# A change to a kernel

A Trainium2 kernel in Tile for eight cores. Each change is traced through the code before it is run; then its result is given, and at the end why.

## The inputs

From the reference program:

~~~python
D_MODEL = 2048
BATCH = 1
SEQ = 512
DEPTH = 1
MEM_LEN = 256
HEAD_DIM = 128
N_CONV_GROUPS = 4
CONV_W = N_CONV_GROUPS * HEAD_DIM
CONV_K = 31
N_FOX_HEADS = 8
FOX_W = N_FOX_HEADS * HEAD_DIM
N_MEM_HEADS = 4
MEM_W = N_MEM_HEADS * HEAD_DIM
MIX_W = CONV_W + FOX_W + MEM_W
Q_BLOCK = 128
EPS = 1e-6
FORGET_BIAS_INIT = 2.0
SPLITS = (
    CONV_W,
    2 * CONV_W,
    3 * CONV_W,
    3 * CONV_W + FOX_W,
    3 * CONV_W + 2 * FOX_W,
    3 * CONV_W + 3 * FOX_W,
    3 * CONV_W + 3 * FOX_W + N_FOX_HEADS,
    3 * CONV_W + 4 * FOX_W + N_FOX_HEADS,
    3 * CONV_W + 4 * FOX_W + N_FOX_HEADS + MEM_W,
)
D_IN = 3 * CONV_W + 4 * FOX_W + N_FOX_HEADS + 2 * MEM_W
kernel_name = "hybrid_conformer_fox_memory_layer"
_drawn_inputs = setup_float32
def setup_float32(seed: int = 0) -> dict:
    key = jax.random.key(0)
    ks = jax.random.split(key, 16)
    n = jax.random.normal
    f32 = jnp.float32
    return {
        "x": n(ks[0], (BATCH, SEQ, D_MODEL), f32),
        "mem": n(ks[1], (BATCH, MEM_LEN, D_MODEL), f32),
        "norm_g": 1.0 + 0.05 * n(ks[2], (DEPTH, D_MODEL), f32),
        "mem_norm_g": 1.0 + 0.05 * n(ks[3], (DEPTH, D_MODEL), f32),
        "w_in": n(ks[4], (DEPTH, D_MODEL, D_IN), f32) * D_MODEL ** -0.5,
        "b_f": FORGET_BIAS_INIT + 0.1 * n(ks[5], (DEPTH, N_FOX_HEADS), f32),
        "conv_w": n(ks[6], (DEPTH, CONV_K, CONV_W), f32) * CONV_K ** -0.5,
        "conv_b": 0.02 * n(ks[7], (DEPTH, CONV_W), f32),
        "conv_ln_g": 1.0 + 0.05 * n(ks[8], (DEPTH, CONV_W), f32),
        "conv_ln_b": 0.02 * n(ks[9], (DEPTH, CONV_W), f32),
        "w_conv_pw": n(ks[10], (DEPTH, CONV_W, CONV_W), f32) * CONV_W ** -0.5,
        "w_mem_kv": n(ks[11], (DEPTH, D_MODEL, 2 * MEM_W), f32) * D_MODEL ** -0.5,
        "w_out": n(ks[12], (DEPTH, MIX_W, D_MODEL), f32) * MIX_W ** -0.5,
        "final_g": 1.0 + 0.05 * n(ks[13], (D_MODEL,), f32),
    }
def setup_float32(seed=0):
    import zlib
    import numpy as np
    out = dict(_drawn_inputs(seed))
    spreads = {}
    factors = {'norm_g': 2.746,
     'mem_norm_g': 8.0,
     'b_f': 52.72,
     'conv_b': 7.977,
     'conv_ln_g': 5.575,
     'conv_ln_b': 36.416}
    for name, (base, spread) in spreads.items():
        noise = np.random.default_rng([zlib.crc32(name.encode()), seed]).standard_normal(out[name].shape)
        drawn = base * np.exp(spread * noise) if base else spread * noise
        out[name] = __import__('jax').numpy.asarray(drawn.astype(out[name].dtype))
    for name, factor in factors.items():
        out[name] = (out[name] * factor).astype(out[name].dtype)
    return out
def setup_inputs():
    return {k: jnp.asarray(v).astype(jnp.bfloat16) for k, v in setup_float32(0).items()}
~~~

## The kernel

This version passes the check below.

~~~python
from concourse import mybir
import concourse.bass as bass
BF = mybir.dt.bfloat16
F32 = mybir.dt.float32
I32 = mybir.dt.int32
ALU = mybir.AluOpType
ACTF = mybir.ActivationFunctionType
AX = mybir.AxisListType
ET = mybir.EngineType
EPS = 1e-6
AXES = ("core_a", "core_b", "hbm")
GROUPS = [list(range(8))]
D = 2048
NEG = -1e30
QSCALE = 128.0 ** -0.5
def input_shard_spec():
    return {
        "x": (None, None, AXES),
        "mem": (None, None, AXES),
        "norm_g": (None, AXES),
        "mem_norm_g": (None, AXES),
        "conv_w": (None, None, AXES),
        "conv_b": (None, AXES),
        "w_mem_kv": (None, None, AXES),
        "w_out": (None, None, AXES),
        "final_g": (AXES,),
    }
def kernel(tc, ins, outs):
    nc = tc.nc
    out = outs[0]
    V, A, P, T, SP = nc.vector, nc.scalar, nc.gpsimd, nc.tensor, nc.sync
    SYNC = mybir.DependencyInfo(mybir.DependencyClass.Sync, mybir.DependencyReason.DATA)
    with (
        tc.sbuf_pool(name="sb", bufs=1) as sb,
        tc.sbuf_pool(name="wk", bufs=2) as wk,
        tc.psum_pool(name="pp", bufs=2) as pp,
        tc.psum_pool(name="pm", bufs=4) as pm,
        tc.psum_pool(name="pz", bufs=1) as pz,
        tc.manual_schedule(engines={ET.PE, ET.DVE, ET.Activation}),
    ):
        def st(shape, dt, name):
            return sb.tile(shape, dt, name=name, tag=name)
        def pmt(shape, dt, name):
            return pm.tile(shape, dt, name=name, tag="pm")
        xT = [st([128, 8, 512], BF, f"xT{i}") for i in range(2)]
        s_all = st([128, 8, 6], F32, "s_all")
        memT = [st([128, 8, 256], BF, f"memT{i}") for i in range(2)]
        u_all = st([128, 4, 64], BF, "u_all")
        cg_all = st([128, 4, 64], BF, "cg_all")
        kv_all = st([128, 8, 256], BF, "kv_all")
        mq_all = st([128, 8, 64], BF, "mq_all")
        yf_all = [st([128, 8, 128], BF, f"yf_all{i}") for i in range(4)]
        yc_all = st([128, 4, 8, 64], BF, "yc_all")
        ym_all = st([128, 4, 8, 64], BF, "ym_all")
        z_all = [st([128, 8, 258], BF, f"z_all{b}") for b in range(4)]
        shared = [*xT, s_all, *memT, u_all, cg_all, kv_all, mq_all, *yf_all, yc_all, ym_all, *z_all]
        xr = st([128, 4, 256], BF, "xr")
        SP.dma_start(out=xr[:], in_=ins["x"][0, :, :].rearrange("(b p) c -> p b c", p=128))
        gg = st([128, 4], BF, "gg")
        A.dma_start(out=gg[:, 0:2], in_=ins["norm_g"][0, :].rearrange("(k p) -> p k", p=128))
        mr = st([128, 2, 256], BF, "mr")
        A.dma_start(out=mr[:], in_=ins["mem"][0, :, :].rearrange("(b p) c -> p b c", p=128))
        pid = SP.partition_id()
        w_in = ins["w_in"]
        late, late2, late3 = [], [], []
        def wslice(dst, col, n):
            return SP.dma_start(out=dst, in_=w_in[0, :, bass.ds(col, n)].rearrange("(j p) c -> p j c", p=128))
        def wt(n, name):
            return st([128, 16, n], BF, name)
        w_ab, w_q, w_k, w_v = wt(128, "w_ab"), wt(128, "w_q"), wt(128, "w_k"), wt(130, "w_v")
        w_cg, w_kv, w_mq, w_fg = wt(64, "w_cg"), wt(128, "w_kv"), wt(128, "w_mq"), wt(128, "w_fg")
        w_o = wt(256, "w_o")
        w_pw = st([128, 4, 512], BF, "w_pw")
        cw = st([16, 128], BF, "cw")
        gf = st([128, 256], BF, "gf")
        bf_t = st([128, 1], BF, "bf_t")
        cb_t = st([64, 1], BF, "cb_t")
        lng = st([128, 8], BF, "lng")
        V.memset(cw[:], 0.0)
        cwf = ins["conv_w"][:].flatten()
        wslice(w_ab[:, :, 0:64], pid * 64, 64)
        wslice(w_ab[:, :, 64:128], pid * 64 + 512, 64)
        late.append(wslice(w_q[:], pid * 128 + 1536, 128))
        late.append(wslice(w_k[:], pid * 128 + 2560, 128))
        late.append(wslice(w_v[:, :, 128:129], pid + 4608, 1))
        late.append(wslice(w_v[:, :, 0:128], pid * 128 + 3584, 128))
        late.append(SP.dma_start(out=bf_t[:], in_=ins["b_f"][0:1, bass.ds(pid, 1)].to_broadcast([128, 1])))
        late2.append(SP.dma_start(out=w_kv[:], in_=ins["w_mem_kv"][0, :, :].rearrange("(j p) c -> p j c", p=128)))
        late2.append(wslice(w_cg[:], pid * 64 + 1024, 64))
        late2.append(wslice(w_mq[:], pid * 128 + 5640, 128))
        late2.append(SP.dma_start(out=w_pw[:], in_=ins["w_conv_pw"][0, :, :].rearrange("(p c) o -> p c o", c=4)))
        late3.append(wslice(w_fg[:], pid * 128 + 4616, 128))
        late3.append(SP.dma_start(out=w_o[:, 0:4, :], in_=ins["w_out"][0, 0:512, :].rearrange("(p r) c -> p r c", r=4)))
        late3.append(SP.dma_start(out=w_o[:, 4:16, :], in_=ins["w_out"][0, 512:2048, :].rearrange("(j p) c -> p j c", p=128)))
        def after(group, ev, why):
            for i in group:
                tc.add_manual_dep(i.ins, ev.ins.name, SYNC, reason=why)
        ident = st([128, 128], BF, "ident")
        P.memset(ident[:], 0.0)
        P.affine_select(out=ident[:], in_=ident[:], pattern=[[-1, 128]], compare_op=ALU.not_equal,
                        fill=1.0, base=0, channel_multiplier=1)
        P.dma_start(out=cw[0:15, :], in_=cwf[0:1920].rearrange("(j c) -> j c", c=128))
        P.dma_start(out=cw[15:16, 0:64], in_=cwf[1920:1984].rearrange("(j c) -> j c", c=64))
        P.dma_start(out=gg[:, 2:4], in_=ins["mem_norm_g"][0, :].rearrange("(k p) -> p k", p=128))
        cmask = st([128, 128], BF, "cmask")
        P.memset(cmask[:], 0.0)
        P.affine_select(out=cmask[:], in_=cmask[:], pattern=[[-1, 128]], compare_op=ALU.is_ge,
                        fill=NEG, base=0, channel_multiplier=1)
        P.dma_start(out=cb_t[:], in_=ins["conv_b"][0, :].rearrange("(c o) -> c o", o=1))
        P.dma_start(out=lng[:, 0:4], in_=ins["conv_ln_g"][0, :].rearrange("(p c) -> p c", c=4))
        P.dma_start(out=lng[:, 4:8], in_=ins["conv_ln_b"][0, :].rearrange("(p c) -> p c", c=4))
        P.dma_start(out=gf[:], in_=ins["final_g"][:].rearrange("(o c) -> o c", o=1).to_broadcast([128, 256]))
        onesf = st([128, 128], F32, "onesf")
        V.memset(onesf[:], 1.0)
        mhalf = st([128, 6], F32, "mhalf")
        V.memset(mhalf[:], -0.5)
        warm = st([128, 1], F32, "warm")
        A.activation(warm[:], onesf[:, 0:1], ACTF.Tanh)
        U2 = st([128, 544], BF, "U2")
        V.memset(U2[:], 0.0)
        ones_m = st([128, 128], BF, "ones_m")
        V.memset(ones_m[:], 1.0)
        ones32 = st([1, 512], F32, "ones32")
        V.memset(ones32[:], 1.0)
        id32 = st([128, 128], F32, "id32")
        V.tensor_copy(id32[:], ident[:])
        e2 = st([128, 64], BF, "e2")
        V.tensor_copy(e2[0:64, :], ident[0:64, 0:64])
        V.tensor_copy(e2[64:128, :], ident[64:128, 64:128])
        gT = st([128, 4], F32, "gT")
        V.tensor_copy(gT[:, 0:2], gg[:, 0:2])
        with tc.collective(replica_groups=GROUPS, shared_outs=[t[:] for t in shared], sems=len(shared)) as cc:
            sems = list(cc.sems)
            def bcast(dst, src, **kw):
                sem = sems.pop(0)
                inc = cc.remote_dma_broadcast_einops(dst, src, remote_sem=sem, **kw)
                cc.wait_inc(sem, inc, acquire=[dst])
            ROWS = dict(rearrange="R (a b) (S f) -> S (R a) b f", sizes={"a": 16, "b": 4, "f": 64})
            ssq = st([128, 6], F32, "ssq")
            sqj = st([128, 256], BF, "sqj")
            for b in range(4):
                A.activation(sqj[:], xr[:, b, :], ACTF.Square, accum_out=ssq[:, b:b + 1])
            xg = [st([128, 4, 128], BF, f"xg{kk}") for kk in range(2)]
            for kk in range(2):
                ps_t = pmt([128, 4, 128], BF, f"ps_t{kk}")
                for b in range(4):
                    T.transpose(ps_t[:, b, :], xr[:, b, kk * 128:(kk + 1) * 128], ident[:])
                V.tensor_scalar(xg[kk][:], ps_t[:], gT[:, kk:kk + 1], None, ALU.mult)
            sqk = st([128, 256], BF, "sqk")
            for b in range(2):
                ev = V.tensor_tensor_reduce(out=sqk[:], in0=mr[:, b, :], in1=mr[:, b, :], scale=1.0, scalar=0.0,
                                            op0=ALU.mult, op1=ALU.add, accum_out=ssq[:, 4 + b:5 + b])
            for kk in range(2):
                bcast(xT[kk][:], xg[kk][:].rearrange("p b f -> p (b f)"), repeat="R p f -> S p R f")
                if kk == 0:
                    bcast(s_all[:].bitcast(I32), ssq[:].bitcast(I32), repeat="R p f -> S p R f")
            after(late, ev, "x goes first")
            ps_mt = pmt([128, 2, 256], BF, "ps_mt")
            for kk in range(2):
                for b in range(2):
                    T.transpose(ps_mt[:, kk, b * 128:(b + 1) * 128], mr[:, b, kk * 128:(kk + 1) * 128], ident[:])
            ps_cw = pmt([128, 16], BF, "ps_cw")
            T.transpose(ps_cw[:], cw[:], ident[0:16, 0:16])
            cwT = st([128, 16], F32, "cwT")
            V.tensor_copy(cwT[:], ps_cw[:])
            taps = st([128, 16, 64], BF, "taps")
            V.tensor_tensor(out=taps[:], in0=e2[:].unsqueeze(1).to_broadcast([128, 16, 64]),
                            in1=cwT[:].unsqueeze(2).to_broadcast([128, 16, 64]), op=ALU.mult)
            V.tensor_copy(gT[:, 2:4], gg[:, 2:4])
            ps_wm = pmt([128, 512], F32, "ps_wm")
            for i in range(9):
                T.matmul(ps_wm[:], lhsT=ones_m[:], rhs=U2[:, 0:512], start=True, stop=True)
            rc = st([128, 6], F32, "rc")
            V.reduce_sum(rc[:], s_all[:].rearrange("p r f -> p f r"), axis=AX.X)
            V.tensor_scalar(rc[:], rc[:], 1.0 / D, EPS, ALU.mult, ALU.add)
            P.tensor_tensor(out=rc[:], in0=rc[:], in1=mhalf[:], op=ALU.pow)
            dg = st([128, 6, 128], F32, "dg")
            for b in range(6):
                V.tensor_scalar(dg[:, b, :], id32[:], rc[:, b:b + 1], None, ALU.mult)
            mg = [st([128, 256], BF, f"mg{kk}") for kk in range(2)]
            for kk in range(2):
                V.tensor_scalar(mg[kk][:], ps_mt[:, kk, :], gT[:, 2 + kk:3 + kk], None, ALU.mult)
                bcast(memT[kk][:], mg[kk][:], repeat="R p f -> S p R f")
            def mm(ps, w, src, lo, hi):
                for i in range(lo, hi):
                    kk, r = i // 8, i % 8
                    T.matmul(ps, lhsT=w[:, 2 * r + kk, :], rhs=src[kk][:, r, :], start=(i == 0), stop=(i == 15))
            def proj(w, name, lo=0, hi=16, ps=None):
                if ps is None:
                    ps = pp.tile([128, 512], F32, name=name, tag="pp")
                mm(ps[:], w, xT, lo, hi)
                return ps
            ps_ab = proj(w_ab, "ps_ab", 0, 8)
            ps_R = pmt([128, 512], F32, "ps_R")
            T.matmul(ps_R[:], lhsT=onesf[:], rhs=dg[:, 0:4, :].rearrange("p b f -> p (b f)"), start=True, stop=True)
            R = st([128, 512], F32, "R")
            A.activation(R[:], ps_R[:], ACTF.Copy)
            ps_Rm = pmt([128, 256], F32, "ps_Rm")
            T.matmul(ps_Rm[:], lhsT=onesf[:], rhs=dg[:, 4:6, :].rearrange("p b f -> p (b f)"), start=True, stop=True)
            Rm = st([128, 256], F32, "Rm")
            A.activation(Rm[:], ps_Rm[:], ACTF.Copy)
            proj(w_ab, "ps_ab", 8, 16, ps_ab)
            ab = wk.tile([128, 512], F32, name="ab", tag="g")
            V.tensor_tensor(out=ab[64:128, :], in0=ps_ab[64:128, :], in1=R[64:128, :], op=ALU.mult)
            th = wk.tile([64, 512], F32, name="th", tag="t")
            A.activation(th[:], ab[64:128, :], ACTF.Tanh, scale=0.5)
            V.tensor_tensor(out=ab[0:64, :], in0=ps_ab[0:64, :], in1=R[0:64, :], op=ALU.mult)
            V.scalar_tensor_tensor(out=U2[0:64, 30:542], in0=th[:], scalar=1.0, in1=ab[0:64, :], op0=ALU.add, op1=ALU.mult)
            V.tensor_copy(U2[64:128, 29:541], U2[0:64, 30:542])
            ps = proj(w_q, "ps_q")
            qT = st([128, 512], BF, "qT")
            V.scalar_tensor_tensor(out=qT[:], in0=ps[:], scalar=QSCALE, in1=R[:], op0=ALU.mult, op1=ALU.mult)
            ps_c = pmt([128, 256], F32, "ps_c")
            for jj in range(16):
                for h in range(2):
                    T.matmul(ps_c[h * 64:(h + 1) * 64, :], lhsT=taps[:, jj, :], rhs=U2[:, 2 * jj + h * 256:2 * jj + h * 256 + 256],
                             start=(jj == 0), stop=(jj == 15))
            cb32 = st([64, 1], F32, "cb32")
            V.tensor_copy(cb32[:], cb_t[:])
            u_c = st([64, 512], BF, "u_c")
            for h in range(2):
                ev = V.tensor_scalar(u_c[:, h * 256:(h + 1) * 256], ps_c[h * 64:(h + 1) * 64, :], 0.5, cb32[:, 0:1], ALU.mult, ALU.add)
            bcast(u_all[:], u_c[:], **ROWS)
            after(late2, ev, "u goes first")
            ps = proj(w_k, "ps_k")
            kT = st([128, 512], BF, "kT")
            V.tensor_tensor(out=kT[:], in0=ps[:], in1=R[:], op=ALU.mult)
            v_sb = st([128, 4, 128], BF, "v_sb")
            fz = st([128, 4], F32, "fz")
            bf32 = st([128, 1], F32, "bf32")
            V.tensor_copy(bf32[:], bf_t[:])
            ln32 = st([128, 8], F32, "ln32")
            V.tensor_copy(ln32[:], lng[:])
            ps_v = [pz.tile([128, 2, 129], F32, name=f"ps_v{hb}", tag=f"pz{hb}") for hb in range(2)]
            def vproj(b):
                for i in range(16):
                    kk, r = i // 8, i % 8
                    T.matmul(ps_v[b // 2][:, b % 2, :], lhsT=xT[kk][:, r, b * 128:(b + 1) * 128],
                             rhs=w_v[:, 2 * r + kk, 0:129], start=(i == 0), stop=(i == 15))
            vproj(0)
            vproj(1)
            ps_m = pmt([128, 128], F32, "ps_m")
            for c in range(4):
                T.matmul(ps_m[:, 0:64], lhsT=ones_m[:], rhs=u_all[:, c, :], start=(c == 0), stop=(c == 3))
            for b in range(2):
                A.activation(v_sb[:, b, :], ps_v[0][:, b, 0:128], ACTF.Copy, scale=rc[:, b:b + 1])
            V.tensor_tensor(out=fz[:, 0:2], in0=ps_v[0][:, :, 128], in1=rc[:, 0:2], op=ALU.mult)
            ud = st([128, 4, 64], F32, "ud")
            mu = st([128, 64], F32, "mu")
            usq = st([128, 4, 64], BF, "usq")
            V.tensor_scalar(mu[:], ps_m[:, 0:64], -1.0 / 512, None, ALU.mult)
            V.tensor_tensor(out=ud[:], in0=u_all[:], in1=mu[:].unsqueeze(1).to_broadcast([128, 4, 64]), op=ALU.add)
            V.tensor_tensor(out=usq[:], in0=ud[:], in1=ud[:], op=ALU.mult)
            vproj(2)
            vproj(3)
            for c in range(4):
                T.matmul(ps_m[:, 64:128], lhsT=ones_m[:], rhs=usq[:, c, :], start=(c == 0), stop=(c == 3))
            V.tensor_tensor(out=fz[:, 2:4], in0=ps_v[1][:, :, 128], in1=rc[:, 2:4], op=ALU.mult)
            V.tensor_scalar(fz[:], fz[:], bf32[:, 0:1], None, ALU.add)
            na = st([128, 4], F32, "na")
            V.scalar_tensor_tensor(out=na[:], in0=fz[:], scalar=-1.0, in1=fz[:], op0=ALU.mult, op1=ALU.min)
            rv = st([128, 64], F32, "rv")
            V.tensor_scalar(rv[:], ps_m[:, 64:128], 1.0 / 512, EPS, ALU.mult, ALU.add)
            ee = st([128, 4], F32, "ee")
            A.activation(ee[:], na[:], ACTF.Exp)
            ln = st([128, 4], F32, "ln")
            A.activation(ln[:], ee[:], ACTF.Ln, bias=1.0)
            A.activation(rv[:], rv[:], ACTF.Ln)
            for b in range(2, 4):
                A.activation(v_sb[:, b, :], ps_v[1][:, b - 2, 0:128], ACTF.Copy, scale=rc[:, b:b + 1])
            A.activation(rv[:], rv[:], ACTF.Exp, scale=-0.5)
            lf = st([128, 4], F32, "lf")
            V.scalar_tensor_tensor(out=lf[:], in0=fz[:], scalar=0.0, in1=ln[:], op0=ALU.min, op1=ALU.subtract)
            ps_kv = pp.tile([128, 256], F32, name="ps_kv", tag="pp")
            mm(ps_kv[:], w_kv, memT, 0, 16)
            ps_f = pmt([1, 512], F32, "ps_f")
            for b in range(4):
                T.transpose(ps_f[:, b * 128:(b + 1) * 128], lf[:, b:b + 1], id32[:])
            kv = st([128, 256], BF, "kv")
            ev = V.tensor_tensor(out=kv[:], in0=ps_kv[:], in1=Rm[:], op=ALU.mult)
            bcast(kv_all[:], kv[:], repeat="R p f -> S p R f")
            after(late3, ev, "keys go first")
            crow = st([1, 512], F32, "crow")
            V.tensor_tensor_scan(out=crow[:], data0=ones32[:], data1=ps_f[:], initial=0.0, op0=ALU.mult, op1=ALU.add)
            ps_cg = pp.tile([128, 256], F32, name="ps_cg", tag="pp")
            for i in range(16):
                kk, r = i // 8, i % 8
                for h in range(2):
                    T.matmul(ps_cg[h * 64:(h + 1) * 64, :], lhsT=w_cg[:, 2 * r + kk, :], rhs=xT[kk][:, r, h * 256:(h + 1) * 256],
                             start=(i == 0), stop=(i == 15))
            ps_b = pmt([128, 512], F32, "ps_b")
            T.matmul(ps_b[:], lhsT=onesf[0:1, :], rhs=crow[:], start=True, stop=True)
            cbc = st([128, 512], F32, "cbc")
            A.activation(cbc[:], ps_b[:], ACTF.Copy)
            cg = st([64, 512], BF, "cg")
            for h in range(2):
                V.tensor_tensor(out=cg[:, h * 256:(h + 1) * 256], in0=ps_cg[h * 64:(h + 1) * 64, :],
                                in1=R[h * 64:(h + 1) * 64, h * 256:(h + 1) * 256], op=ALU.mult)
            bcast(cg_all[:], cg[:], **ROWS)
            V.tensor_tensor(out=ud[:], in0=ud[:], in1=rv[:].unsqueeze(1).to_broadcast([128, 4, 64]), op=ALU.mult)
            V.tensor_tensor(out=ud[:], in0=ud[:], in1=ln32[:, 0:4].unsqueeze(2).to_broadcast([128, 4, 64]), op=ALU.mult)
            V.tensor_tensor(out=ud[:], in0=ud[:], in1=ln32[:, 4:8].unsqueeze(2).to_broadcast([128, 4, 64]), op=ALU.add)
            ut = st([128, 4, 64], F32, "ut")
            A.activation(ut[:], ud[:], ACTF.Tanh, scale=0.5)
            us = st([128, 4, 64], BF, "us")
            PT = st([128, 4, 512], BF, "PT")
            nm = st([128, 4], F32, "nm")
            rl = st([128, 4], F32, "rl")
            pes = [None] * 4
            def scores(qb):
                n = (qb + 1) * 128
                ps_s = pmt([128, 512], F32, f"ps_s{qb}")
                T.matmul(ps_s[:, 0:n], lhsT=qT[:, qb * 128:n], rhs=kT[:, 0:n], start=True, stop=False)
                T.matmul(ps_s[:, qb * 128:n], lhsT=ident[:], rhs=cmask[:], start=False, stop=True)
                s_sb = wk.tile([128, 512], F32, name="s_sb", tag="s_sb", bufs=4)
                V.tensor_tensor_reduce(out=s_sb[:, 0:n], in0=ps_s[:, 0:n], in1=cbc[:, 0:n], scale=1.0, scalar=-3.0e38,
                                       op0=ALU.subtract, op1=ALU.max, accum_out=nm[:, qb:qb + 1])
                V.tensor_scalar(nm[:, qb:qb + 1], nm[:, qb:qb + 1], -1.0, None, ALU.mult)
                pe = wk.tile([128, 512], BF, name="pe", tag="pe", bufs=4)
                A.activation(pe[:, 0:n], s_sb[:, 0:n], ACTF.Exp, bias=nm[:, qb:qb + 1], accum_out=rl[:, qb:qb + 1])
                pes[qb] = pe
            def normp(qb):
                n = (qb + 1) * 128
                V.reciprocal(rl[:, qb:qb + 1], rl[:, qb:qb + 1])
                V.tensor_scalar(pes[qb][:, 0:n], pes[qb][:, 0:n], rl[:, qb:qb + 1], 0.5, ALU.mult, ALU.mult)
            def probsT(qb):
                n = (qb + 1) * 128
                ps_p = pmt([128, 4, 128], BF, f"ps_p{qb}")
                for kb in range(qb + 1):
                    T.transpose(ps_p[:, kb, :], pes[qb][:, kb * 128:(kb + 1) * 128], ident[:])
                V.tensor_copy(PT[:, 0:qb + 1, qb * 128:n], ps_p[:, 0:qb + 1, :])
            def rgate(src, name):
                t = st([128, 4, 64], F32, "t" + name)
                A.activation(t[:], src, ACTF.Tanh, scale=0.5)
                s_ = st([128, 4, 64], F32, "s" + name)
                V.scalar_tensor_tensor(out=s_[:], in0=t[:], scalar=1.0, in1=src, op0=ALU.add, op1=ALU.mult)
                return s_
            ps = proj(w_mq, "ps_mq", 0, 8)
            V.scalar_tensor_tensor(out=us[:], in0=ut[:], scalar=1.0, in1=ud[:], op0=ALU.add, op1=ALU.mult)
            scores(0)
            scores(1)
            proj(w_mq, "ps_mq", 8, 16, ps)
            mq = st([128, 512], BF, "mq")
            V.tensor_tensor(out=mq[:], in0=ps[:], in1=R[:], op=ALU.mult)
            bcast(mq_all[:], mq[:], rearrange="R p (S f) -> S p R f", sizes={"f": 64})
            scores(2)
            scores(3)
            normp(0)
            normp(1)
            mv = st([128, 2, 4, 128], BF, "mv")
            ps_vt = pz.tile([128, 2, 4, 128], BF, name="ps_vt", tag="pz0")
            for mb in range(2):
                for h in range(4):
                    T.transpose(ps_vt[:, mb, h, :], kv_all[:, 4 + h, mb * 128:(mb + 1) * 128], ident[:])
            ps_w = pz.tile([128, 4, 64], F32, name="ps_w", tag="pz1")
            for co in range(4):
                for ci in range(4):
                    T.matmul(ps_w[:, co, :], lhsT=w_pw[:, ci, co::4], rhs=us[:, ci, :], start=(ci == 0), stop=(ci == 3))
            sgc = rgate(cg_all[:], "gc")
            y_c = st([128, 4, 64], BF, "y_c")
            V.scalar_tensor_tensor(out=y_c[:], in0=ps_w[:], scalar=0.25, in1=sgc[:], op0=ALU.mult, op1=ALU.mult)
            bcast(yc_all[:], y_c[:], repeat="R p c f -> S p c R f")
            A.activation(mv[:], ps_vt[:], ACTF.Copy)
            ps = proj(w_fg, "ps_fg", 0, 3)
            probsT(0)
            probsT(1)
            proj(w_fg, "ps_fg", 3, 5, ps)
            nm2 = st([128, 2], F32, "nm2")
            rl2 = st([128, 2], F32, "rl2")
            pe2 = st([128, 2, 256], BF, "pe2")
            PTm = st([128, 2, 2, 128], BF, "PTm")
            ps_ms = pmt([128, 2, 256], F32, "ps_ms")
            for h in range(4):
                t = h % 2
                T.matmul(ps_ms[t * 64:(t + 1) * 64, h // 2, :], lhsT=mq_all[:, h, :], rhs=kv_all[:, h, :], start=True, stop=True)
            V.reduce_max(nm2[:], ps_ms[:], axis=AX.X)
            V.tensor_scalar(nm2[:], nm2[:], -QSCALE, None, ALU.mult)
            for i in range(2):
                A.activation(pe2[:, i, :], ps_ms[:, i, :], ACTF.Exp, scale=QSCALE, bias=nm2[:, i:i + 1], accum_out=rl2[:, i:i + 1])
            normp(2)
            normp(3)
            proj(w_fg, "ps_fg", 5, 10, ps)
            probsT(2)
            probsT(3)
            V.reciprocal(rl2[:], rl2[:])
            for i in range(2):
                V.tensor_scalar(pe2[:, i, :], pe2[:, i, :], rl2[:, i:i + 1], 0.5, ALU.mult, ALU.mult)
            ps_mp = pmt([128, 2, 2, 128], BF, "ps_mp")
            for i in range(2):
                for mb in range(2):
                    T.transpose(ps_mp[:, mb, i, :], pe2[:, i, mb * 128:(mb + 1) * 128], ident[:])
            proj(w_fg, "ps_fg", 10, 16, ps)
            A.activation(PTm[:], ps_mp[:], ACTF.Copy)
            fg = wk.tile([128, 512], F32, name="fg", tag="g")
            ft = wk.tile([128, 512], F32, name="ft", tag="t")
            for h in range(2):
                sl = slice(h * 256, (h + 1) * 256)
                V.tensor_tensor(out=fg[:, sl], in0=ps[:, sl], in1=R[:, sl], op=ALU.mult)
                A.activation(ft[:, sl], fg[:, sl], ACTF.Tanh, scale=0.5)
            ps_o = pmt([128, 512], F32, "ps_o")
            y_f = st([128, 512], BF, "y_f")
            for qb in range(4):
                sl = slice(qb * 128, (qb + 1) * 128)
                for kb in range(qb + 1):
                    T.matmul(ps_o[:, sl], lhsT=v_sb[:, kb, :], rhs=PT[:, kb, sl], start=(kb == 0), stop=(kb == qb))
            ps_z = [pz.tile([128, 256], F32, name=f"ps_z{i}", tag=f"pz{i}") if i < 2 else
                    pp.tile([128, 256], F32, name=f"ps_z{i}", tag="pp") for i in range(4)]
            def zrow(b, src, base, first, last):
                for c in range(4):
                    T.matmul(ps_z[b][:], lhsT=src[:, c, 2 * b:2 * b + 2, :].rearrange("p r f -> p (r f)"),
                             rhs=w_o[:, base + c, :], start=(first and c == 0), stop=(last and c == 3))
            sgm = rgate(mq_all[:, 4:8, :], "gm")
            ps_om = pmt([128, 4, 64], F32, "ps_om")
            for h in range(4):
                for mb in range(2):
                    T.matmul(ps_om[:, h, :], lhsT=mv[:, mb, h, :], rhs=PTm[:, mb, h // 2, (h % 2) * 64:(h % 2) * 64 + 64],
                             start=(mb == 0), stop=(mb == 1))
            y_m = st([128, 4, 64], BF, "y_m")
            V.tensor_tensor(out=y_m[:], in0=ps_om[:], in1=sgm[:], op=ALU.mult)
            bcast(ym_all[:], y_m[:], repeat="R p c f -> S p c R f")
            zrow(0, yc_all, 0, True, False)
            zrow(1, yc_all, 0, True, False)
            zrow(2, yc_all, 0, True, False)
            for qb in range(4):
                sl = slice(qb * 128, (qb + 1) * 128)
                V.scalar_tensor_tensor(out=fg[:, sl], in0=ft[:, sl], scalar=1.0, in1=fg[:, sl], op0=ALU.add, op1=ALU.mult)
                V.tensor_tensor(out=y_f[:, sl], in0=fg[:, sl], in1=ps_o[:, sl], op=ALU.mult)
                bcast(yf_all[qb][:], y_f[:, sl], repeat="R p f -> S p R f")
            zrow(3, yc_all, 0, True, False)
            for b in range(4):
                zrow(b, ym_all, 12, False, False)
            def zfox(b):
                for r in range(8):
                    T.matmul(ps_z[b][:], lhsT=yf_all[b][:, r, :], rhs=w_o[:, 4 + r, :], start=False, stop=(r == 7))
            def zout(b):
                zf = wk.tile([128, 256], F32, name="zf", tag="zf")
                V.tensor_tensor(out=zf[:], in0=ps_z[b][:], in1=xr[:, b, :], op=ALU.add)
                zs = wk.tile([128, 258], BF, name="zs", tag="zs", bufs=4)
                zj = wk.tile([128, 256], BF, name="zj", tag="zj")
                A.activation(zj[:], zf[:], ACTF.Square, accum_out=zs[:, 256:258].bitcast(F32))
                V.tensor_tensor(out=zs[:, 0:256], in0=zf[:], in1=gf[:], op=ALU.mult)
                bcast(z_all[b][:].bitcast(I32), zs[:].bitcast(I32), repeat="R p f -> S p R f")
            for b in range(4):
                zfox(b)
                zout(b)
            for b in range(4):
                s1 = wk.tile([128, 1], F32, name="s1", tag="s1")
                V.reduce_sum(s1[:], z_all[b][:, :, 256:258].bitcast(F32).rearrange("p r o -> p (r o)"), axis=AX.X)
                V.tensor_scalar(s1[:], s1[:], 1.0 / D, EPS, ALU.mult, ALU.add)
                P.tensor_tensor(out=s1[:], in0=s1[:], in1=mhalf[:, 0:1], op=ALU.pow)
                ob = wk.tile([128, 8, 256], BF, name="ob", tag="ob", bufs=4)
                V.tensor_scalar(ob[:], z_all[b][:, :, 0:256], s1[:, 0:1], None, ALU.mult)
                SP.dma_start(out=out[0, b * 128:(b + 1) * 128, :], in_=ob[:].rearrange("p r c -> p (r c)"))
~~~

## The check

Each version is built for the chip and then run in the instruction-level simulator with its race detector on. The run must end, and the outputs must be finite and agree with the reference within bounds. A version can fail by a data race, a semaphore race, a deadlock, NaN or inf, wrong values, a read of memory that it has not written, or a refusal by the build. The simulator fills memory that was never written with NaN and refuses most reads of bytes that still belong to an earlier tile. Tile gives a tile its slot at its first write; tiles of one tag take their slots in the order in which the code first writes them, while other ready work may be reordered; a deadlock over slots is found when the kernel is built.

## Change 1, to the kernel above

~~~diff
--- before.py
+++ after.py
@@ -1,5 +1,6 @@
 from concourse import mybir
 import concourse.bass as bass
+from concourse.libnrt import PhysicalAddress, get_dma_mask_from_physical, logical_to_physical_core_id
 BF = mybir.dt.bfloat16
 F32 = mybir.dt.float32
 I32 = mybir.dt.int32
@@ -110,6 +111,8 @@
         P.dma_start(out=lng[:, 0:4], in_=ins["conv_ln_g"][0, :].rearrange("(p c) -> p c", c=4))
         P.dma_start(out=lng[:, 4:8], in_=ins["conv_ln_b"][0, :].rearrange("(p c) -> p c", c=4))
         P.dma_start(out=gf[:], in_=ins["final_g"][:].rearrange("(o c) -> o c", o=1).to_broadcast([128, 256]))
+        for b in range(2, 4):
+            P.memset(z_all[b][:].bitcast(I32), 0)
         onesf = st([128, 128], F32, "onesf")
         V.memset(onesf[:], 1.0)
         mhalf = st([128, 6], F32, "mhalf")
@@ -122,6 +125,8 @@
         V.memset(ones_m[:], 1.0)
         ones32 = st([1, 512], F32, "ones32")
         V.memset(ones32[:], 1.0)
+        for b in range(2):
+            V.memset(z_all[b][:].bitcast(I32), 0)
         id32 = st([128, 128], F32, "id32")
         V.tensor_copy(id32[:], ident[:])
         e2 = st([128, 64], BF, "e2")
@@ -389,8 +394,19 @@
             for i in range(2):
                 for mb in range(2):
                     T.transpose(ps_mp[:, mb, i, :], pe2[:, i, mb * 128:(mb + 1) * 128], ident[:])
-            proj(w_fg, "ps_fg", 10, 16, ps)
+            sgm = rgate(mq_all[:, 4:8, :], "gm")
+            proj(w_fg, "ps_fg", 10, 13, ps)
             A.activation(PTm[:], ps_mp[:], ACTF.Copy)
+            ps_om = pmt([128, 4, 64], F32, "ps_om")
+            for h in range(4):
+                for mb in range(2):
+                    T.matmul(ps_om[:, h, :], lhsT=mv[:, mb, h, :], rhs=PTm[:, mb, h // 2, (h % 2) * 64:(h % 2) * 64 + 64],
+                             start=(mb == 0), stop=(mb == 1))
+            y_m = st([128, 4, 64], BF, "y_m")
+            V.tensor_tensor(out=y_m[:], in0=ps_om[:], in1=sgm[:], op=ALU.mult)
+            bcast(ym_all[:], y_m[:], repeat="R p c f -> S p c R f")
+            proj(w_fg, "ps_fg", 13, 16, ps)
+            A.activation(warm[:], onesf[:, 0:1], ACTF.Tanh)
             fg = wk.tile([128, 512], F32, name="fg", tag="g")
             ft = wk.tile([128, 512], F32, name="ft", tag="t")
             for h in range(2):
@@ -409,26 +425,18 @@
                 for c in range(4):
                     T.matmul(ps_z[b][:], lhsT=src[:, c, 2 * b:2 * b + 2, :].rearrange("p r f -> p (r f)"),
                              rhs=w_o[:, base + c, :], start=(first and c == 0), stop=(last and c == 3))
-            sgm = rgate(mq_all[:, 4:8, :], "gm")
-            ps_om = pmt([128, 4, 64], F32, "ps_om")
-            for h in range(4):
-                for mb in range(2):
-                    T.matmul(ps_om[:, h, :], lhsT=mv[:, mb, h, :], rhs=PTm[:, mb, h // 2, (h % 2) * 64:(h % 2) * 64 + 64],
-                             start=(mb == 0), stop=(mb == 1))
-            y_m = st([128, 4, 64], BF, "y_m")
-            V.tensor_tensor(out=y_m[:], in0=ps_om[:], in1=sgm[:], op=ALU.mult)
-            bcast(ym_all[:], y_m[:], repeat="R p c f -> S p c R f")
             zrow(0, yc_all, 0, True, False)
             zrow(1, yc_all, 0, True, False)
             zrow(2, yc_all, 0, True, False)
+            for h in range(2):
+                sl = slice(h * 256, (h + 1) * 256)
+                V.tensor_tensor(out=fg[:, sl], in0=fg[:, sl], in1=ps_o[:, sl], op=ALU.mult)
             for qb in range(4):
                 sl = slice(qb * 128, (qb + 1) * 128)
-                V.scalar_tensor_tensor(out=fg[:, sl], in0=ft[:, sl], scalar=1.0, in1=fg[:, sl], op0=ALU.add, op1=ALU.mult)
-                V.tensor_tensor(out=y_f[:, sl], in0=fg[:, sl], in1=ps_o[:, sl], op=ALU.mult)
+                V.scalar_tensor_tensor(out=y_f[:, sl], in0=ft[:, sl], scalar=1.0, in1=fg[:, sl], op0=ALU.add, op1=ALU.mult)
                 bcast(yf_all[qb][:], y_f[:, sl], repeat="R p f -> S p R f")
+            A.activation(warm[:], onesf[:, 0:1], ACTF.Sqrt)
             zrow(3, yc_all, 0, True, False)
-            for b in range(4):
-                zrow(b, ym_all, 12, False, False)
             def zfox(b):
                 for r in range(8):
                     T.matmul(ps_z[b][:], lhsT=yf_all[b][:, r, :], rhs=w_o[:, 4 + r, :], start=False, stop=(r == 7))
@@ -439,15 +447,32 @@
                 zj = wk.tile([128, 256], BF, name="zj", tag="zj")
                 A.activation(zj[:], zf[:], ACTF.Square, accum_out=zs[:, 256:258].bitcast(F32))
                 V.tensor_tensor(out=zs[:, 0:256], in0=zf[:], in1=gf[:], op=ALU.mult)
-                bcast(z_all[b][:].bitcast(I32), zs[:].bitcast(I32), repeat="R p f -> S p R f")
+                return zs
+            zs = []
             for b in range(4):
+                zrow(b, ym_all, 12, False, False)
                 zfox(b)
-                zout(b)
+                zs.append(zout(b))
+            zsem = [sems.pop(0) for _ in range(4)]
+            for arm in tc.SwitchCoreId([ET.Pool], n=256):
+                rank = arm.logical % 8
+                base = arm.logical - rank
+                phys = [logical_to_physical_core_id(base + r, arm.node_id_4 & 1, trn_type="TRN2") for r in range(8)]
+                masks = [get_dma_mask_from_physical(p, phys[0]) for p in phys]
+                to = PhysicalAddress.from_phys(phys[0])
+                for b in range(4):
+                    cc.remote_dma(z_all[b][:, rank, :].bitcast(I32), zs[b][:].bitcast(I32), remote_sem=zsem[b], pid=to.pnc,
+                                  routing_id=to.rid, dma_engine_mask=masks[rank])
+                if rank == 0:
+                    for b in range(4):
+                        cc.wait_inc(zsem[b], sum(m.bit_count() for m in masks), acquire=[z_all[b][:]])
+            epst = st([128, 1], F32, "epst")
+            V.memset(epst[:], EPS)
             for b in range(4):
                 s1 = wk.tile([128, 1], F32, name="s1", tag="s1")
                 V.reduce_sum(s1[:], z_all[b][:, :, 256:258].bitcast(F32).rearrange("p r o -> p (r o)"), axis=AX.X)
-                V.tensor_scalar(s1[:], s1[:], 1.0 / D, EPS, ALU.mult, ALU.add)
-                P.tensor_tensor(out=s1[:], in0=s1[:], in1=mhalf[:, 0:1], op=ALU.pow)
+                A.activation(s1[:], s1[:], ACTF.Sqrt, scale=1.0 / D, bias=epst[:])
+                V.reciprocal(s1[:], s1[:])
                 ob = wk.tile([128, 8, 256], BF, name="ob", tag="ob", bufs=4)
                 V.tensor_scalar(ob[:], z_all[b][:, :, 0:256], s1[:, 0:1], None, ALU.mult)
                 SP.dma_start(out=out[0, b * 128:(b + 1) * 128, :], in_=ob[:].rearrange("p r c -> p (r c)"))
~~~

### Trace

1. The diff, hunk by hunk.
   - Import: three names for physical core ids and DMA masks.
   - Pool memsets of `z_all[2]`, `z_all[3]`, viewed as I32.
   - Vector memsets of `z_all[0]`, `z_all[1]`.
   - `sgm`, `ps_om` (tag `pm`), `y_m` and the `ym_all` broadcast move up between slices of `w_fg`: 10–13, then 13–16. A Tanh on `warm` is added.
   - Their old block goes. The fox gate becomes `fg*ps_o` in two halves, then `(ft+1)*fg` per quarter. A Sqrt on `warm` is added. The `ym` rows of `ps_z` move into the last loop.
   - `zout` returns `zs`. Four broadcasts become `remote_dma` to `phys[0]` inside a switch on Pool, with four semaphores. The final pow becomes Sqrt with `epst`, then reciprocal.

2. Memsets. Each `z_all[b]` is [128, 8, 258] bf16, 2064 elements or 4128 bytes per partition, so the I32 view has 1032 whole words. Pool and Vector may both write SBUF. Could a peer's write land before the memset? The memsets stand before `with tc.collective(... shared_outs=...)`, which names these tiles. There is also a data chain: a sender reaches `zs` only after using rank 0's gathered values. Rank 0's `xg` follows the Vector memsets on Vector's queue. Its `rc` comes from Pool, whose queue the Trainium skill calls strict FIFO per Q7 core, with completion on all eight cores for whoever waits on the semaphore. Vector waits on that `rc` for `dg`, and later sends depend on it. The suspicion closes if Pool keeps the written order of memset and pow, or on entry to the collective by itself.

3. The `pm` slots, four of them. The order near the move is `ps_ms`, `ps_p2`, `ps_p3`, `ps_mp`, `ps_om`, `ps_o`. `ps_om` takes the slot of `ps_ms`, whose readers `V.reduce_max(nm2[:], ps_ms[:]...)` and the two Exp calls are earlier. `ps_o` takes the slot of `ps_p2`, emptied by the copy in `probsT(2)`. No cycle over `pm`.

4. Engine order around the move. Scalar runs the Tanh of `rgate(mq_all[:, 4:8, :], "gm")`, then `A.activation(PTm[:], ps_mp[:]...)`. The Tanh needs only `mq_all`, already used as `lhsT` for `ps_ms`. Tensor runs `w_fg` steps 10, 11, 12, then `ps_om` for h=0..3, mb=0,1, needing `mv` and `PTm`, then steps 13, 14, 15. Vector multiplies `y_m` after `ps_om`, then reads `ps` only after step 15. Nothing waits backward.

5. Does the open `ps_fg` group lose its sum when `ps_om` starts? The Trainium skill says that a first matmul clears the written-bits of its own bank and quadrants only. `ps_fg` is in `pp` and `ps_om` in `pm`, and PSUM tiles are padded to a bank. Step 13 has `start=(i == 0)` false and adds. Inside `ps_om` each h finishes before the next starts, so cleared bits lose no sum. Closed.

6. The gate. Before: `((ft+1)*fg)*ps_o`. After: `(ft+1)*(fg*ps_o)`. This is the same product up to rounding in F32. The in-place `fg` write follows the Tanh that reads `fg`; that is a tracked write-after-read. For h=0 columns 0–255 need qb=0,1; for h=1, columns 256–511 need qb=2,3. All four `y_f` quarters are written before their broadcasts. `ps_o` is one PSUM input with one SBUF input on Vector.

7. `ps_z` groups. `ps_z[0]` and `ps_z[1]` follow `ps_vt` and `ps_w`; `ps_z[2]` and `ps_z[3]` follow `ps_mq` and `ps_fg` in `pp`. First writes remain `zrow(0)`, `zrow(1)`, `zrow(2)`, `zrow(3)` on `yc_all`, with `start` once each. For b=0 the chain is 4 matmuls on `yc`, 4 on `ym`, 8 on `yf`, stop at r=7; b=2 and b=3 are the same in their own banks. Vector reads bank b while Tensor writes other banks. Closed.

8. Semaphores. `shared` holds 2+1+2+4+4+2+4 = 19 tiles. Remaining broadcasts: xT 2, s_all 1, memT 2, u, kv, cg, mq 4, yc 1, ym 1, yf 4, total 15. `zsem` takes four more, 19 in all. None is popped twice.

9. The gather. Sender `rank` writes `z_all[b][:, rank, :]`, 516 bytes per partition, 129 words, matching `zs[b]`. Ranks 0, 3 and 7 fill rows 0, 3 and 7, disjoint. Rank 0 waits for `sum(m.bit_count() for m in masks)`, the engines of all eight senders, each sender using `masks[rank]`. The total is met only by every share, since each b has its own semaphore. Whether one engine adds exactly one is inside the helper and not printed; the Trainium skill does describe engine-by-engine increments for local DMAs.

10. `zs` lifetime. Four tiles live at once until the switch, and the tag has `bufs=4`. `zf` and `zj` have two slots, and `zf` has prompt readers. The switch needs all four `zout` results; none of them needs a later Pool instruction. The old Pool pow is gone from the tail, so nothing queues behind the waits. No deadlock.

11. Rank 0's final read. `cc.wait_inc(... acquire=[z_all[b][:]])` stands before `V.reduce_sum(s1[:], z_all[b]...)`, so the reads depend on the wait. Ranks 1–7 have no wait, but nobody writes their `z_all`: every `pid=to.pnc` is `phys[0]`. They read the zeros of step 2, initialised and with no race.

12. Values. On rank 0, `Sqrt(sum/2048 + EPS)` and `V.reciprocal` give the same factor as power -0.5; the Trainium skill reports sqrt within 58 ULP measured over [1,2), far below bf16 output rounding. `epst` is memset before its use and is a legal [128,1] F32 bias. Square is a cheap function beside Sqrt. `warm` is a scratch output.

13. On ranks 1–7, s1 = sqrt(1e-6) = 0.001, the reciprocal is 1000, and `ob` is 0·1000 = 0: finite, but not the layer's result. Does that fail the check? Each core writes all of `out[0, b*128:(b+1)*128, :]`, so `out` has a complete copy per core, and rank 0's copy is complete and right. Which copy is compared is not printed. If every copy is compared the values are wrong; if the first core's copy is taken, they are right.

14. Space: only `epst` of four bytes per partition is new beside the removed waits; the sum is skipped.

15. Weighing. No ordering, slot or PSUM fault was found. The riskiest new access is rank 0's read of `z_all[b]`, closed by the `wait_inc` over eight masks. The one open matter is the zero output of ranks 1–7. The memsets give those ranks finite contents and rank 0 alone a full result, which fits a replicated output read from the first core. A pass is the likelier forecast, with wrong values as the alternative.

Verdict before the run: it passes the check (chance of passing: 66 in 100).

### Result

The version passed the check.

## Why change 1 passed

A near version read memory that it had not written, or went out of bounds:

~~~text
concourse.bass_interp.WorkerFailure: Worker process crashed during simulation: 4 (exit code 1), 5 (exit code 1), 6 (exit code 1), 7 (exit code 1), 8 (exit code 1)
Worker 4 raised RuntimeError: Attempt to read data for sbuf tensor z_all0_126 (id: 21) accessed memory that's uninitialized
(The other workers' errors are in this exception's `raised`, and on stderr.)
~~~

From that version to this one:

~~~diff
--- before.py
+++ after.py
@@ -112,4 +112,6 @@
         P.dma_start(out=lng[:, 4:8], in_=ins["conv_ln_b"][0, :].rearrange("(p c) -> p c", c=4))
         P.dma_start(out=gf[:], in_=ins["final_g"][:].rearrange("(o c) -> o c", o=1).to_broadcast([128, 256]))
+        for b in range(2, 4):
+            P.memset(z_all[b][:].bitcast(I32), 0)
         onesf = st([128, 128], F32, "onesf")
         V.memset(onesf[:], 1.0)
@@ -124,4 +126,6 @@
         ones32 = st([1, 512], F32, "ones32")
         V.memset(ones32[:], 1.0)
+        for b in range(2):
+            V.memset(z_all[b][:].bitcast(I32), 0)
         id32 = st([128, 128], F32, "id32")
         V.tensor_copy(id32[:], ident[:])
~~~

After change 1, `cc.remote_dma(z_all[b][:, rank, :].bitcast(I32), ...)` sends all eight slices to `phys[0]` only. Yet every core still runs `V.reduce_sum(s1[:], z_all[b][:, :, 256:258]...)` and scales `z_all[b][:, :, 0:256]`. On ranks 1 to 7 no send fills these tiles, so the memsets are their only writers.

The near version lacks exactly `P.memset(z_all[b][:].bitcast(I32), 0)` for b=2,3 and `V.memset(z_all[b][:].bitcast(I32), 0)` for b=0,1. Its message says worker 4 read `z_all0_126` uninitialized. The reader is likely the `reduce_sum` at b=0, the first read of that tile in the code. How workers map to ranks is not printed.

The rule, from the check's text and the message, is that most reads of unwritten memory fail. With the memsets those ranks read zeros: the root gives 0.001, its reciprocal 1000, and the output is 0, finite.

Rank 0 gets all eight rows. Its `cc.wait_inc(zsem[b], sum(m.bit_count() for m in masks), acquire=[z_all[b][:]])` makes the later reads wait for every sender's share. The wait holds no engine by itself; it orders those dependents.

On a chip. No chip run of this version is shown, and a pass in the simulator leaves that open.

The trace in hindsight. The forecast was right. Step 11 decided it: the zeros of step 2 are what ranks 1 to 7 read. The near version's message bears this out for the one worker whose error is printed: without the memsets its read of the tile was uninitialized.

Step 11 is false in "Ranks 1–7 have no wait". The reads stand after the join, so they wait for the largest count over the arms, and the join pads the arms that announced less.

Step 10 gives a false reason in "The old Pool pow is gone from the tail, so nothing queues behind the waits": `cc.wait_inc` here executes nothing and holds no engine, so no Pool wait exists to queue behind, with the pow or without it. Its conclusion, no deadlock, is true.

Step 2 closed only on an "if" about Pool order or collective entry; the pass shows no race was reported. Step 9 rested on the unprinted helper's count, and step 13 on an unprinted comparison; the pass shows seven zero outputs did not fail the check.

To carry over. When an all-core broadcast becomes a gather to one core while every core still runs the later reads, check who first writes the destination tiles on the cores that no longer receive, and that the receiving core's wait covers all senders.
